# A change to a kernel

A Trainium2 kernel in raw Bass. Each change is traced through the code before it is run; then its result is given, and at the end why.

## The inputs

From the reference program:

~~~python
D_MODEL = 1024
BATCH = 1
SEQ = 512
DEPTH = 2
HEAD_DIM = 64
N_EVEN = (DEPTH + 1) // 2
N_ODD = DEPTH // 2
NORM_EPS = 1e-6
D_FF = ((8 * D_MODEL // 3 + 255) // 256) * 256
POOL_WINDOWS = (2, 4, 8, 16)
POOL_GROUPS = len(POOL_WINDOWS)
POOL_WIDTH = D_MODEL // 4
POOL_GC = POOL_WIDTH // POOL_GROUPS
ATTN_Q_HEADS = (3 * D_MODEL // 4) // HEAD_DIM
ATTN_KV_HEADS = ATTN_Q_HEADS // 3
GQA_GROUP = ATTN_Q_HEADS // ATTN_KV_HEADS
WINDOW = 128
ATTN_BLOCK = 128
ROPE_THETA = 10000.0
EVEN_IN = POOL_WIDTH + (ATTN_Q_HEADS + 2 * ATTN_KV_HEADS) * HEAD_DIM
EVEN_MIX = POOL_WIDTH + ATTN_Q_HEADS * HEAD_DIM
CONV_CH = D_MODEL // 2
CONV_K = 31
SSM_INNER = D_MODEL
SSM_HEAD_DIM = 64
SSM_HEADS = SSM_INNER // SSM_HEAD_DIM
SSM_GROUPS = 4
SSM_STATE = 128
SSM_CONV = 4
SSM_CHUNK = 128
SSM_XBC = SSM_INNER + 2 * SSM_GROUPS * SSM_STATE
ODD_IN = 2 * CONV_CH + SSM_INNER + SSM_XBC + 2 * SSM_HEADS
ODD_MIX = CONV_CH + SSM_INNER
GRID_W = 64
Q_BLOCK = 128
EPS = 1e-6
def setup_inputs(seed=0):
    out = dict(first_inputs(seed))
    for name, value in second_inputs(seed + 1).items():
        if name != "x":
            out[name + "_2"] = value
    return out
def setup_inputs(seed=0):
    import zlib
    import numpy as np
    out = dict(_drawn_inputs(seed))
    spreads = {}
    factors = {'ev_sink': 8.0,
     'cv_ln_b': 4.383,
     'ssm_conv_b': 2.782,
     'q_norm_g_2': 7.412,
     'k_norm_g_2': 7.501,
     'q_a_norm_g_2': 5.779}
    for name, (base, spread) in spreads.items():
        noise = np.random.default_rng([zlib.crc32(name.encode()), seed]).standard_normal(out[name].shape)
        drawn = base * np.exp(spread * noise) if base else spread * noise
        out[name] = jnp.asarray(drawn.astype(out[name].dtype))
    for name, factor in factors.items():
        out[name] = (out[name] * factor).astype(out[name].dtype)
    return out
~~~

## The kernel

This version passes the check below. Parts that the changes do not touch are left out, as marked.

~~~python
from contextlib import ExitStack
import concourse.bass as bass
import numpy as np
from concourse import mybir
P = 128
S = 512
D = 1024
KD = D // P
F = 2816
NF = F // P
EPS = 1e-6
RING = 6
# ... lines 13 to 19 stand in the diff
FIRST = OPEN + WHOLE
SUM_K, FACTOR_K = 0, 4
DOWN = (8, 8, 6)
ACCS = 5
STAT, SPREAD = 5, 6
TURNED, HEADS = 5, (4, 7)
BEHIND = 3
F2 = 4096
NH = F2 // 2 // P
HD = 64
NEG = -1e30
POOL_W, Q_HEADS, KV_HEADS = 256, 12, 4
EVEN_PAIRS = [(0, 3), (1, 4), (2, 5), (6, 9), (7, 10), (8, 11)]
EVEN_ORDER = [("lin", 0), ("lin", 1), ("lin", 2), ("lin", 3), ("lin", 4), ("rot", 2), ("rot", 3)]
for _i in range(5, 10):
    EVEN_ORDER += [("lin", _i)] + ([("grp", (_i - 7) // 2)] if _i in (7, 9) else []) + [("rot", _i - 1)]
EVEN_ORDER += [("val", 0), ("rot", 9), ("val", 1), ("turn", 0), ("turn", 1)]
# ... lines 37 to 41 left out
QR, KR = 3, 2
RAWS = 5
# ... lines 44 to 48 left out
class Counts:
# ... lines 50 to 62 left out
    def at(self, name):
        return self.marks.get(name, 0)
# ... lines 65 to 71 left out
    def add(self, name, n):
        self.marks[name] = self.at(name) + n
# ... lines 74 to 82 left out
def build(nc, t, stop=99):
    with ExitStack() as ctx:
# ... lines 85 to 96 left out
        w_raw, = over("w_lo", ("w_raw", [P, RING, 1024], F32))
        w_lo = sb("w_lo", [P, RING, 1024], F32R)
        w_hi = sb("w_hi", [P, RING, 1024], F32R)
# ... lines 100 to 128 left out
        o_cb, o_y = over("hh", *[(n + "_", s, d) for n, s, d in odd_fixed], ("o_cb", [P, 2, 4, S], F32),
                         ("o_y", [P, KD, S], F32))[-2:]
# ... lines 131 to 133 left out
        mid2 = [("b_qk", [P, RAWS, S], F32), ("b_va", [P, S], F32), ("b_rot", [P, P], F32), ("gap2", [P, 2 * S - P], F32)]
# ... lines 135 to 142 left out
        hh2, hl2, y_b = over("hh", ("hh2", [P, NH, S], F32R), ("hl2", [P, NH, S], F32R), ("y_b", [P, KD, S], F32))
# ... lines 144 to 147 left out
        bank = [ctx.enter_context(nc.psum_tensor(f"bank{i}", [P, S], F32)) for i in range(8)]
        gains_loaded, x_loaded = sem("gains_loaded"), [sem(f"x_loaded{i}") for i in range(PIECES)]
        pool_made, dve_made = sem("pool_made"), sem("dve_made")
        w_loaded = [sem(f"w_loaded{i}") for i in range(RING)]
# ... lines 152 to 156 left out
        x_ready, x_squared = sem("x_ready"), sem("x_squared")
        squares_added, c_added = sem("squares_added"), sem("c_added")
        squares_summed, std_ready = sem("squares_summed"), sem("std_ready")
# ... lines 160 to 179 left out
        up_done, rstd2_ready, cn_ready = sem("up_done"), sem("rstd2_ready"), sem("cn_ready")
# ... lines 181 to 190 left out
        def half(h):
            return slice(h * HALF, (h + 1) * HALF)
        def load(sp, g, src):
            if g >= RING:
                sp.wait_ge(blocks_done, block_done(g - RING))
            sp.dma_start(w_raw[:, g % RING, 0:src.shape[1]], src).then_inc(w_loaded[g % RING], 16)
        def round_to(act, n):
            for g in range(rounded[0], min(n, len(widths))):
                act.wait_ge(w_loaded[g % RING], (g // RING + 1) * 16)
                act.activation(w_hi[:, g % RING, 0:widths[g]], w_raw[:, g % RING, 0:widths[g]], ACT.Copy)\
                   .then_inc(w_rounded, 1)
                rounded[0] = g + 1
        def round_ahead(act, g):
            round_to(act, g + AHEAD + 1)
        def rest_block(pool, g):
            slot, width = g % RING, widths[g]
            pool.wait_ge(w_rounded, g + 1)
            for at in range(0, width, PIECE):
                part = slice(at, min(at + PIECE, width))
                ins = pool.tensor_tensor(w_lo[:, slot, part], w_raw[:, slot, part], w_hi[:, slot, part].bitcast(F32), ALU.subtract)
            ins.then_inc(w_rest, 1)
        def three(pe, out, slot, k, hi, lo, first, last):
            wh, wl = w_hi[:, slot, k * P:(k + 1) * P], w_lo[:, slot, k * P:(k + 1) * P]
            pe.matmul(out, wh, hi, start=first, stop=False)
            pe.matmul(out, wh, lo, start=False, stop=False)
            return pe.matmul(out, wl, hi, start=False, stop=last)
        def products(pe, out, slot, hi, lo, first, last):
            for k in range(len(hi)):
                mm = three(pe, out, slot, k, hi[k], lo[k], first and k == 0, last and k == len(hi) - 1)
            mm.then_inc(blocks_done, 1)
        def sum_squares(pe, src, first, mean=0, to=STAT):
            for n in range(4):
                mm = pe.matmul(bank[to][:, n:n + 1], src[:, n * P:(n + 1) * P], meancol[:, mean:mean + 1],
                               start=first and n == 0, stop=True, skip_group_check=True)
            mm.then_inc(squares_summed, 1)
        def spread(pe, c, to=SPREAD):
# ... lines 227 to 230 left out
        def std(act, c, n, source=STAT):
            act.wait_ge(squares_summed, c.squares + n)
            act.activation(stat[:, 0, 0:4], bank[source][:, 0:4], ACT.Sqrt, bias=EPS).then_inc(std_ready, 1)
        def rstd(dve, c):
            dve.wait_ge(std_ready, c.at("std") + 1)
            dve.reciprocal(stat[:, 1, 0:4], stat[:, 0, 0:4]).then_inc(rstd_ready, 1)
            dve.wait_ge(spread_ready, c.norms + 1)
        def post_sums_pe(pe, e, h):
            pe.wait_ge(sum_used, 2 + e.sums)
            pe.wait_ge(y_squared, e.at("ysq") - 1 + h)
            for n in (2 * h, 2 * h + 1):
                tok = slice(n * P, (n + 1) * P)
# ... lines 243 to 257 left out
        def post_rstd_dve(dve, e, h):
            dve.wait_ge(std_ready, e.at("std") + 1 + h)
            dve.reciprocal(stat[:, 1, 2 * h:2 * h + 2], stat[:, 0, 2 * h:2 * h + 2]).then_inc(rstd_ready, 1)
        def post_end(c):
            c.norms += 2
            c.add("std", 2)
            c.squares += 2
        def tail_pe(pe, k, e, parts):
            T, g = k.tiles, k.blocks
            for h in range(2):
                pe.wait_ge(acc_drained, acc_free(T + h))
                n = 0
                for b, (hi, lo) in enumerate(parts):
                    if h == 0:
                        pe.wait_ge(w_rest, g + b + 1)
                    for q in range(len(hi)):
# ... lines 274 to 277 left out
                        mm = three(pe, bank[(T + h) % ACCS][:, 0:HALF], (g + b) % RING, q, hi[q][:, half(h)], lo[q][:, half(h)],
# ... lines 279 to 283 left out
                    mm.then_inc(half_done, 1)
            k.tiles += 2
            k.blocks += len(parts)
        def tail_square_act(act, c, e, h, y=None):
            if y is not None:
                act.wait_ge(acc_drained, drained(e.tiles - 2 + h))
                src = y[:, KD - 1, half(h)]
            else:
                act.wait_ge(*((half_done, e.at("half")) if h == 0 else (blocks_done, block_done(e.blocks - 1))))
                src = bank[(e.tiles - 2 + h) % ACCS][:, 0:HALF]
            act.activation(sq[:, 1, half(h)], src, ACT.Square).then_inc(y_squared, 1)
        def tail_copy_dve(dve, e, h, y, added):
            src = bank[(e.tiles - 2 + h) % ACCS][:, 0:HALF]
            if added:
                dve.wait_ge(*((half_done, e.at("half")) if h == 0 else (blocks_done, block_done(e.blocks - 1))))
                dve.tensor_tensor(y[:, KD - 1, half(h)], y[:, KD - 1, half(h)], src, ALU.add).then_inc(acc_drained, 1)
# ... lines 300 to 306 stand in the diff
            def scaled(i):
                h, k = divmod(i, KD)
                if i % KD == 0:
                    dve.wait_ge(spread_ready, e.norms + 1 + h)
                if i >= 4:
                    dve.wait_ge(x_ready, e.xr + i - 3)
                at[i] = ch.step(dve.scalar_tensor_tensor(
                    out=tmp[:, i // 2 % 2, half(i % 2)], in0=y[:, k, half(h)], scalar=gains[:, gain, k:k + 1],
                    in1=bank[SPREAD + h][:, 0:HALF], op0=ALU.mult, op1=ALU.mult))
            scaled(0)
            for i in range(2 * KD):
                h, k = divmod(i, KD)
# ... lines 319 to 327 stand in the diff
                    scaled(i + 1)
                for j in lows(i):
                    low(j)
        def lows(i):
            return [j for j in (i - 1, i) if j >= 0 and (j < i) == (j % KD < KD - 1)]
        def pre_dve(dve, ch, e, gain, prev):
            c = e.copy()
            if prev is not None:
                post_end(c)
            def low(i):
                h, k = divmod(i, KD)
                dve.wait_ge(xh_ready, c.xn + i + 1)
                dve.scalar_tensor_tensor(out=xl[:, k, half(h)], in0=x[:, k, half(h)], scalar=gains[:, gain, k:k + 1],
                                         in1=xh[:, k, half(h)].bitcast(F32), op0=ALU.mult, op1=ALU.subtract)\
                   .then_inc(xl_ready, 1)
            if prev is None:
                for i in range(2 * KD):
                    low(i)
            else:
                grow_dve(dve, ch, e, *prev, low)
            dve.wait_ge(x_squared, c.at("sq") + 2 * KD)
            for k in range(1, KD):
                ins = dve.tensor_tensor(sqsum[:], work[:, 0, :] if k == 1 else sqsum[:], work[:, k, :], ALU.add)
                if k < KD - 1:
                    ch.link(ins)
                else:
# ... lines 354 to 360 stand in the diff
                post_std_act(act, e, 0)
                post_end(c)
            else:
                act.wait_ge(gains_loaded, 16)
            for i in range(2 * KD):
                h, k = divmod(i, KD)
                if first:
                    act.wait_ge(x_loaded[i // (2 * KD // PIECES)], 16)
                else:
                    act.wait_ge(x_ready, e.xr + i + 1)
# ... lines 371 to 386 stand in the diff
            c = e.copy()
            if not first:
                post_end(c)
            for j in range(OPEN):
                pe.wait_ge(acc_drained, acc_free(T + j))
            pe.wait_ge(w_rest, B + OPEN - (1 if late else 0))
            def high(i, tiles):
                h, k = divmod(i, KD)
                for j in tiles:
                    out, slot = bank[(T + j) % ACCS][:, half(h)], (B + j) % RING
                    pe.matmul(out, w_hi[:, slot, k * P:(k + 1) * P], xh[:, k, half(h)], start=k == 0, stop=False)
                    pe.matmul(out, w_lo[:, slot, k * P:(k + 1) * P], xh[:, k, half(h)], start=False, stop=False)
            def low(i, tiles):
                h, k = divmod(i, KD)
                pe.wait_ge(xl_ready, c.xn + i + 1)
                for j in tiles:
                    out, slot = bank[(T + j) % ACCS][:, half(h)], (B + j) % RING
# ... lines 404 to 406 left out
            for i in range(2 * KD):
                if i == SUMS_B and not first:
                    post_sums_pe(pe, e, 1)
                if i == SPREAD_B and not first:
                    post_spread_pe(pe, e, 1)
                many = OPEN - 1 if i < late else OPEN
                if late and i == late:
                    pe.wait_ge(w_rest, B + OPEN)
                    for j in range(late):
                        high(j, (OPEN - 1,))
                        if j < late - 1:
                            low(j, (OPEN - 1,))
                pe.wait_ge(xh_ready, c.xn + i + 1)
                high(i, range(many))
                for j in lows(i):
                    low(j, range(many))
            for j in range(OPEN, FIRST):
                pe.wait_ge(acc_drained, acc_free(T + j))
                pe.wait_ge(w_rest, B + j + 1)
                for k in range(KD):
                    if j == FIRST - 1 and k == SUM_K:
                        pe.wait_ge(x_added, c.at("xadd") + 1)
                        sum_squares(pe, sqsum, True)
                    if j == FIRST - 1 and k == FACTOR_K:
                        spread(pe, c)
                    mm = three(pe, bank[(T + j) % ACCS][:], (B + j) % RING, k, xh[:, k, :], xl[:, k, :], k == 0, k == KD - 1)
                mm.then_inc(blocks_done, 1)
            if FACTOR_K == KD:
                spread(pe, c)
        def pre_end(c, first):
            if not first:
# ... lines 438 to 440 left out
            c.add("std", 1)
# ... lines 442 to 445 left out
        def square(act, c, k, src):
            if k >= 2:
                act.wait_ge(squares_added, c.at("added") + max(1, k - 2))
            act.activation(sq[:, k % 2, :], src[:, k, :], ACT.Square).then_inc(x_squared, 1)
        def add_squares(pool, c, n=KD):
            for k in range(1, n):
                pool.wait_ge(x_squared, c.at("sq") + k + 1)
                if k >= 2:
                    pool.wait_ge(squares_added, c.at("added") + k - 1)
                pool.tensor_tensor(sqsum[:], sq[:, 0, :] if k == 1 else sqsum[:], sq[:, k % 2, :], ALU.add)\
                    .then_inc(squares_added, 1)
        def norm_dve(dve, c, src, gain):
            rstd(dve, c)
            def scaled(k):
                if k >= 2:
                    dve.wait_ge(xl_ready, c.xn + k - 1)
                dve.scalar_tensor_tensor(
                    out=tmp[:, k % 2, :], in0=src[:, k, :], scalar=gain(k),
# ... lines 464 to 469 left out
                dve.tensor_tensor(xl[:, k, :], tmp[:, k % 2, :], xh[:, k, :].bitcast(F32), ALU.subtract)\
                   .then_inc(xl_ready, 1)
            dve.wait_ge(xl_ready, c.xn + KD)
        def norm_end(c):
            c.norms += 1
            c.add("std", 1)
            c.add("sq", KD)
            c.add("added", KD - 1)
            c.squares += 1
            c.xn += KD
            c.add("xnr", KD)
        def y_act(act, c, m, y):
            act.wait_ge(sum_used, c.sums + m + 1)
            act.wait_ge(acc_drained, drained(c.tiles + m))
            act.activation(sq[:, m % 2, :], y[:, m, :], ACT.Square).then_inc(y_squared, 1)
# ... lines 485 to 491 stand in the diff
            dve.tensor_copy(y[:, m, :], bank[(c.tiles + m) % ACCS][:]).then_inc(acc_drained, 1)
        def y_sum(dve, c, m):
            dve.wait_ge(y_squared, c.at("ysq") + m + 1)
            dve.wait_ge(sum_used, 2 + c.sums + m)
            dve.tensor_tensor(sqsum[:], sqsum[:], sq[:, m % 2, :], ALU.add).then_inc(sum_used, 1)
        def out_end(c):
            c.tiles += KD + 1
            c.sums += KD - 1
            c.add("ysq", KD + 1)
            c.add("half", 1)
        def ffn_sp(sp, c, i):
            g = c.blocks
            for j in range(2 * NF):
                load(sp, g + j, t["ffn_up"][i, j])
            g += 2 * NF
# ... lines 507 to 509 left out
        def ffn_pe(pe, c, e):
            B, T = c.blocks, c.tiles
            for j in range(FIRST, 2 * NF):
                pe.wait_ge(acc_drained, acc_free(T + j))
                pe.wait_ge(w_rest, B + j + 1)
                products(pe, bank[(T + j) % ACCS][:], (B + j) % RING, *xs_of(xh, xl, KD), True, True)
# ... lines 516 to 526 left out
        def ffn_act(act, c, e):
            B, T, H = c.blocks, c.tiles, c.hidden
# ... lines 529 to 538 left out
        def ffn_dve(dve, ch, c):
            B, T, H = c.blocks, c.tiles, c.hidden
# ... lines 541 to 562 left out
        def stream_sp(sp, g, arr, n, at=None, then=None):
# ... lines 564 to 570 left out
        def xs_of(hi, lo, n, first=0):
            return [hi[:, first + k, :] for k in range(n)], [lo[:, first + k, :] for k in range(n)]
        def take_block(pe, c):
# ... lines 574 to 576 left out
            return g % RING
# ... lines 578 to 583 left out
        def out_pe(pe, c, e, parts, first=0):
            for m in range(first, KD - 1):
# ... lines 586 to 588 left out
        def out_act(act, c, nblk, g0, y, done=0):
            load_sqrt(act)
            for m in range(KD - 1):
                for b in range(nblk):
                    if nblk * m + b >= done:
                        round_to(act, min(g0 + nblk * m + b + AHEAD + 1, g0 + nblk * (KD - 1) + RING))
                y_act(act, c, m, y)
            tail_act(act, c, g0 + nblk * KD - 1, nblk)
        def out_dve(dve, ch, c, nblk, g0, y):
            y_begin(dve, ch)
            for m in range(KD - 1):
                dve.wait_ge(blocks_done, block_done(g0 + nblk * m + nblk - 1))
# ... lines 601 to 725 left out
        def even_units():
            units = []
            for j, pair in enumerate(EVEN_PAIRS):
                keys = pair[0] // 3 // 2
                for n in range(NB):
                    lo, hi = max(n - 1, 0), min(n + 1, NB - 1)
                    halves = (slice(0, HD), slice(HD, P))
# ... lines 733 to 742 left out
        def even_sp(sp, c):
# ... lines 744 to 749 left out
            stream_sp(sp, c.blocks, t["ev_in"], 12, RING - 1, tables)
# ... lines 751 to 759 left out
        def even_pe(pe, c, e):
            k = Counts()
            k.blocks = c.blocks + FIRST
            for n, (kind, i) in list(enumerate(EVEN_ORDER))[FIRST:]:
# ... lines 764 to 773 left out
                elif kind == "rot":
# ... lines 775 to 786 left out
            B, T = c.blocks + 12, c.tiles + len(EVEN_ORDER)
            def columns_of(ks):
                for q in ks:
                    for m in range(OPEN):
                        mm = three(pe, bank[(T + m) % ACCS][:], (B + m) % RING, q, m_hi[:, q, :], m_lo[:, q, :],
# ... lines 792 to 805 left out
        def even_act(act, c):
            g = c.blocks
            for n, (kind, i) in enumerate(EVEN_ORDER):
                if kind in ("lin", "val"):
                    if n >= FIRST:
# ... lines 811 to 822 left out
        def even_dve(dve, ch, c):
# ... lines 824 to 833 left out
            def pools(i):
# ... lines 835 to 838 left out
                rows = slice(HD, P) if i == 0 else slice(0, P)
# ... lines 840 to 846 left out
            for n, (kind, i) in enumerate(EVEN_ORDER):
# ... lines 848 to 860 left out
                elif kind == "rot":
# ... lines 862 to 869 left out
                elif kind == "grp":
                    side += 1
                    dve.wait_ge(side_done, side)
                    dve.wait_ge(rotated, sum(k == "rot" for k, _ in EVEN_ORDER[:n]))
# ... lines 874 to 898 left out
        def odd_sp(sp, c):
# ... lines 900 to 903 left out
            stream_sp(sp, c.blocks, t["od_in"], ODD_LINS, RING - 1, tables)
# ... lines 905 to 908 left out
        def odd_pool(pool, c):
# ... lines 910 to 927 left out
            k.add("added", CONV_T - 1)
            for n in range(2 * KD):
                if n == RING:
# ... lines 931 to 943 left out
        def odd_end(c):
# ... lines 945 to 948 left out
            c.add("std", 1)
            c.squares += 2
            c.add("sq", CONV_T)
            c.add("added", CONV_T - 1)
# ... lines 953 to 956 left out
        def odd_pe(pe, c, e):
            k = c.copy()
            k.blocks += FIRST
            for n in range(FIRST, LAST):
# ... lines 961 to 964 left out
            for n in range(4):
                tok = slice(n * P, (n + 1) * P)
# ... lines 967 to 982 left out
            for s in range(n + 2):
# ... lines 984 to 996 left out
                elif s == LN_AT + 2:
                    spread(pe, k, 1)
                    k.norms += 1
                elif s == LN_AT + 10:
                    pe.wait_ge(squares_added, c.at("added") + CONV_T - 1)
                    sum_squares(pe, sqsum, True, 1, 0)
                elif s == LN_AT + 13:
                    spread(pe, k, 1)
# ... lines 1005 to 1017 left out
                if 0 <= s - 2 < n:
                    head, st = units[s - 2]
                    half, pair = slice(head % 2 * HD, (head % 2 + 1) * HD), head // 2
# ... lines 1021 to 1023 left out
                    out, cols = bank[2 + pair % 2], slice(head * HD, (head + 1) * HD)
# ... lines 1025 to 1030 left out
            k.add("added", CONV_T - 1)
            B, T = c.blocks + ODD_LINS, T + 9
# ... lines 1033 to 1035 left out
            for k4 in range(CONV_T):
                pe.wait_ge(g_split, k4 + 1)
                if k4 == 2:
                    pe.wait_ge(squares_added, k.at("added") + KD - 1)
                    sum_squares(pe, sqsum, True)
                for m in range(2):
                    three(pe, bank[(T + m) % ACCS][:], (B + 2 * m) % RING, k4, g_hi[:, k4, :], g_lo[:, k4, :], k4 == 0, False)
            spread(pe, k)
            for k8 in range(KD):
                pe.wait_ge(xl_ready, c.xn + k8 + 1)
                for m in range(2):
                    b, at = divmod(CONV_T + k8, 8)
                    mm = three(pe, bank[(T + m) % ACCS][:], (B + 2 * m + b) % RING, at, xh[:, k8, :], xl[:, k8, :],
# ... lines 1049 to 1054 left out
        def odd_act(act, c):
            act.wait_ge(odd_loaded, 32)
            act.activation(o_a[:, 0:1], o_small[0:32, ALOG:ALOG + 1], ACT.Exp).then_inc(a_ready, 1)
            B, T = c.blocks, c.tiles
# ... lines 1059 to 1082 left out
            y_k.add("added", CONV_T - 1)
            y_k.add("std", 1)
# ... lines 1085 to 1088 left out
            for s, (head, st) in enumerate(ssm_units()):
# ... lines 1090 to 1106 left out
                elif s == LN_AT + 11:
                    std(act, c, 2, 0)
# ... lines 1109 to 1121 left out
            std(act, y_k, 1)
# ... lines 1123 to 1126 left out
            out_act(act, k, 2, B + LAST, o_y, 1)
        def odd_dve(dve, ch, c):
            B, T = c.blocks, c.tiles
# ... lines 1130 to 1138 left out
            last = {}
            def tap():
# ... lines 1141 to 1143 left out
                if i in last:
                    dve.wait_ge(dve_step, last[i])
                last[i] = ch.step(conv(dve, i, j))
# ... lines 1147 to 1242 left out
            for s in range(n + 3):
# ... lines 1244 to 1251 left out
                elif s == LN_AT + 12:
                    dve.wait_ge(std_ready, c.at("std") + 1)
# ... lines 1254 to 1279 left out
                                             in1=bank[2 + j % 2][:], op0=ALU.mult, op1=ALU.add).then_inc(pair_read, 1)
                    dve.wait_ge(pair_read, j + 1)
                    dve.tensor_tensor(o_x[:, j, :], o_x[:, j, :], o_z[:, j, :], ALU.mult).then_inc(gated, 1)
            for i in range(CONV_T):
                dve.wait_ge(g_rounded, i + 1)
                dve.tensor_tensor(g_lo[:, i, :], tmp[:, i % 2, :], g_hi[:, i, :].bitcast(F32), ALU.subtract)\
                   .then_inc(g_split, 1)
            dve.wait_ge(g_split, CONV_T)
            dve.wait_ge(gated, KD)
            k.norms += 2
            k.add("std", 1)
            norm_dve(dve, k, o_x, lambda j: o_small[:, NG + j:NG + j + 1])
            k.tiles = T2 + 9
            out_dve(dve, ch, k, 2, B + LAST, o_y)
        COS_A, SIN_A, COS_B, SIN_B, ROT_A, ROT_B = 0, S, 2 * S, 3 * S, 4 * S, 4 * S + P
        NORMS2 = [("cq", i) for i in range(QR)] + [("kv", i) for i in range(KR)] + [("qk", i) for i in (4, 0, 1, 2, 3)]
# ... lines 1296 to 1302 stand in the diff
        ORDER2 += [("upn", 2), ("upn", 3)] + [("kn", i) for i in range(4)] + [("vb", i) for i in range(4)]
        STEPS2 = ("sum", "add")
        TILES2 = [item for item in ORDER2 if item[0] not in STEPS2]
        UPS2 = [item for item in ORDER2 if item[0] in ("upr", "upn")]
        ROTS2 = [item for item in ORDER2 if item[0] in ("rot", "rotkr", "rotup")]
        SIDES2 = 3 + 1
        UP_TILES = (2, 2, 2)
        def mix2_blocks():
            return [1024] * len(LINS2) + [n * QR * P for n in UP_TILES] + [1024, 1024] + [1024] * (3 * KD) + [1024] * KD
        def grouped_units():
            halves = (slice(0, HD), slice(HD, P))
            return [dict(q=[[b_qk[half, j, n * P:(n + 1) * P]] for half in halves], k=[[b_qk[half, 4, :]] for half in halves],
                         keys=S, col=8 * j + 2 * n, n=n, nsink=None, masks=[],
                         v=[[b_va[:, m * P + half.start:m * P + half.stop] for m in range(4)] for half in halves],
                         hi=ya_hi[:, j, :], lo=ya_lo[:, j, :])
                    for j in range(4) for n in range(4)]
        def latent_units():
            halves = (slice(0, HD), slice(HD, P))
            quarters = [slice(32 * i, 32 * i + 32) for i in range(4)]
# ... lines 1322 to 1329 left out
        def mix2_sp(sp, c, i):
            def tables():
                sp.wait_ge(blocks_done, block_done(c.blocks - 1))
                sp.dma_start(b_tab[:], t["tab_b"]).then_inc(tables_loaded, 16)
                sp.dma_start(b_small[:], t["b_small"][i]).then_inc(tables_loaded, 16)
            g = c.blocks
            stream_sp(sp, g, t["b_in"][i], len(LINS2), RING - 1, tables)
            g += len(LINS2)
            w = QR * P
            for b, n in enumerate(UP_TILES):
                load(sp, g + b, t["b_up"][i][:, 2 * b * w:(2 * b + n) * w])
            g += 3
            stream_sp(sp, g, t["b_kv"][i], 2)
            stream_sp(sp, g + 2, t["b_gates"][i], 3 * KD)
            stream_sp(sp, g + 2 + 3 * KD, t["b_out"][i], KD)
        def mix2_end(c):
            c.blocks += len(mix2_blocks())
            c.tiles += len(TILES2)
            c.add("side", SIDES2 + len(ROTS2))
            c.add("rotated", len(ROTS2))
            c.add("sq", len(NORMS2))
            c.squares += GQ + 4
            c.add("std", 3)
            c.add("rstd2", 3)
            c.xn += QR + KR
            attend_end(c, grouped_units())
            attend_end(c, latent_units())
            c.tiles += 4 * KD
            c.add("tables", 1)
            out_end(c)
        def stat_cols(i):
            return slice(8 * i, 8 * i + 8) if i < RAWS else slice(8 * RAWS + 4 * (i - RAWS), 8 * RAWS + 4 * (i - RAWS) + 4)
        def b_sq(q):
            return work[:, 3 + q % 5, :]
        b_vt = work[:, 1, :]
        ROOTS2 = {KV: slice(8 * RAWS, 48), GK: slice(32, 8 * RAWS), GQ + 3: slice(0, 32)}
        def rotated_tile(kind, i):
            if kind == "rotkr":
                return b_kr[:], ("kr", 0)
            if kind == "rotup":
                return b_qr[:, i, :], ("upr", i)
            return b_qk[:, i, :], ("qk", i) if i < 4 else ("spread", i)
        def mix2_pe(pe, c, e):
            k = c.copy()
            k.blocks += FIRST
            kn_slot = vb_slot = None
            def sums(s):
                if s < GK:
                    pe.wait_ge(c_added, 2 * c.at("tables") + s + 1)
                    src, col, mean = b_sq(0 if s == CQ else QR), stat_cols(RAWS + s).start, 2 + s
                else:
                    q = QR + KR + s - GK
                    pe.wait_ge(x_squared, c.at("sq") + q + 1)
                    src, col = b_sq(q), stat_cols(NORMS2[q][1]).start
                for n in range(4):
                    tok = slice(n * P, (n + 1) * P)
                    if s < GK:
# ... lines 1387 to 1393 left out
            for kind, i in ORDER2:
                if kind == "sum":
                    sums(i)
                if kind in STEPS2:
                    continue
                n += 1
                tile = c.tiles + n
                out = bank[tile % ACCS][:]
                if kind in ("qk", "cq", "kv", "kr", "va"):
                    if n >= FIRST:
                        project(pe, k, tile, [xs_of(xh, xl, KD)])
                elif kind == "turn":
                    pe.wait_ge(acc_drained, acc_free(tile))
                    pe.wait_ge(acc_drained, drained(c.tiles + TILES2.index(("va", 0))))
                    for m in range(4):
                        mm = pe.transpose(out[:, m * P:(m + 1) * P], b_vt[:, m * P:(m + 1) * P], ident[:])
                    mm.then_inc(side_done, 1)
                elif kind == "spread":
                    pe.wait_ge(acc_drained, acc_free(tile))
                    pe.wait_ge(rstd2_ready, c.at("rstd2") + (2 if i < RAWS else 1))
                    col = stat_cols(i).start
                    for m in range(4):
                        many = 2 if i < RAWS else 1
                        for half in range(many):
                            r = stat[:, 0, col + many * m + half:col + many * m + half + 1].to_broadcast([P, P // many])
                            rows = slice(half * HD, (half + 1) * HD) if many == 2 else slice(0, P)
                            mm = pe.matmul(out[rows, m * P:(m + 1) * P], r, ident[:], start=True, stop=True)
                    mm.then_inc(side_done, 1)
                elif kind in ("rot", "rotkr", "rotup"):
                    src, made = rotated_tile(kind, i)
                    turn = b_rot[:] if kind == "rot" and i < 4 else b_tab[:, ROT_A:ROT_A + P] if kind == "rot" else \
                        b_tab[:, ROT_B:ROT_B + P]
                    pe.wait_ge(acc_drained, acc_free(tile))
                    pe.wait_ge(acc_drained, drained(c.tiles + TILES2.index(made)))
                    pe.wait_ge(tables_loaded, 48 + 32 * (c.at("tables") + 1))
                    pe.matmul(out, turn, src, start=True, stop=True).then_inc(side_done, 1)
                elif kind in ("upr", "upn"):
                    u = UPS2.index((kind, i))
# ... lines 1432 to 1454 left out
                else:
# ... lines 1456 to 1458 left out
                    tok = slice(i * P, (i + 1) * P)
# ... lines 1460 to 1494 left out
        def mix2_act(act, c, layer):
# ... lines 1496 to 1498 left out
            for kind, i in ORDER2:
                if kind == "sum" and i in ROOTS2:
                    act.wait_ge(squares_summed, c.squares + i + 1)
                    act.activation(stat[:, 0, ROOTS2[i]], bank[STAT][:, ROOTS2[i]], ACT.Sqrt, bias=EPS).then_inc(std_ready, 1)
# ... lines 1503 to 1508 left out
                if kind in ("qk", "cq", "kv"):
                    q = NORMS2.index((kind, i))
                    act.wait_ge(acc_drained, drained(T + n))
                    if q >= 5:
                        act.wait_ge(squares_summed, c.squares + max(q - 5 - KR, KV) + 1)
                    dst = b_qk[:, i, :] if kind == "qk" else c_raw[:, i if kind == "cq" else QR + i, :]
                    act.activation(b_sq(q), dst, ACT.Square).then_inc(x_squared, 1)
                elif kind == "spread" and i >= RAWS:
                    for q in range(QR if i == RAWS else KR):
                        j = q if i == RAWS else QR + q
                        if q == (QR if i == RAWS else KR) - 1:
                            act.wait_ge(acc_drained, drained(T + n))
                        else:
                            act.wait_ge(cn_ready, (QR + KR - 2) * c.at("tables") + (q if i == RAWS else QR - 1 + q) + 1)
# ... lines 1523 to 1540 left out
        def mix2_dve(dve, ch, c):
            T, B, L = c.tiles, c.blocks, c.at("tables")
            side, rots = c.at("side"), c.at("rotated")
            dve.wait_ge(tables_loaded, 48 + 32 * (L + 1))
            xn = c.xn
            n, lins = -1, 0
            for kind, i in ORDER2:
                if kind == "add":
                    first, many = (0, QR) if i == CQ else (QR, KR)
                    dve.wait_ge(x_squared, c.at("sq") + first + many)
                    for q in range(first + 1, first + many):
                        ins = dve.tensor_tensor(b_sq(first), b_sq(first), b_sq(q), ALU.add)
                        if q < first + many - 1:
                            ch.link(ins)
                    ins.then_inc(c_added, 1)
                if kind == "sum":
                    if i in ROOTS2:
                        dve.wait_ge(std_ready, c.at("std") + 1 + list(ROOTS2).index(i))
                        dve.reciprocal(stat[:, 0, ROOTS2[i]], stat[:, 0, ROOTS2[i]]).then_inc(rstd2_ready, 1)
                    if i == GQ + 3:
                        dve.wait_ge(rstd2_ready, c.at("rstd2") + 3)
                        ch.link(dve.tensor_scalar(stat[:, 1, 8:40], stat[:, 0, 0:32], -HD ** -0.5, None, ALU.mult))
                        ch.link(dve.tensor_scalar(stat[:, 0, 0:32], stat[:, 0, 0:32], HD ** -0.5, None, ALU.mult))
                if kind in STEPS2:
                    continue
                n += 1
                src = bank[(T + n) % ACCS]
                if (kind, i) in LINS2:
                    dve.wait_ge(blocks_done, block_done(B + lins))
                    lins += 1
                if (kind, i) == ("qk", 4):
                    ch.link(dve.tensor_scalar(b_rot[:], b_tab[:, ROT_A:ROT_A + P], b_small[:, 0:1], None, ALU.mult))
                if kind == "qk":
                    dve.tensor_tensor(b_qk[:, i, :], src[:], factor, ALU.mult).then_inc(acc_drained, 1)
                elif kind in ("cq", "kv"):
                    dve.tensor_tensor(c_raw[:, i if kind == "cq" else QR + i, :], src[:], factor, ALU.mult)\
                       .then_inc(acc_drained, 1)
                elif kind == "kr":
                    dve.tensor_tensor(b_kr[:], src[:], factor, ALU.mult).then_inc(acc_drained, 1)
                elif kind == "va":
# ... lines 1581 to 1585 left out
                elif kind == "spread" and i < RAWS:
# ... lines 1587 to 1590 left out
                elif kind == "spread":
                    side += 1
                    dve.wait_ge(side_done, side)
                    many = QR if i == RAWS else KR
                    for q in range(many):
                        j = q if i == RAWS else QR + q
# ... lines 1597 to 1605 left out
                elif kind in ("rot", "rotkr", "rotup"):
                    side, rots = side + 1, rots + 1
                    dst, _ = rotated_tile(kind, i)
                    cos, sin = (COS_A, SIN_A) if kind == "rot" else (COS_B, SIN_B)
# ... lines 1610 to 1612 left out
                    if kind == "rot" and i < 4:
                        dve.wait_ge(x_squared, c.at("sq") + NORMS2.index(("qk", i)) + 1)
# ... lines 1615 to 1619 left out
                elif kind in ("upr", "upn"):
# ... lines 1621 to 1623 left out
                    else:
                        dve.wait_ge(up_done, 9 * L + u // 2 + 1)
                    dve.tensor_copy(b_qr[:, i, :] if kind == "upr" else b_qn[:, i, :], src[:]).then_inc(acc_drained, 1)
                elif kind == "kn":
                    if i == 3:
                        dve.wait_ge(blocks_done, block_done(B + len(LINS2) + 3))
                    else:
                        dve.wait_ge(up_done, 9 * L + 3 + i + 1)
                    dve.tensor_copy(b_kn[:, i, :], src[:]).then_inc(acc_drained, 1)
                elif kind == "vb":
                    if i == 3:
                        dve.wait_ge(blocks_done, block_done(B + len(LINS2) + 4))
                    else:
                        dve.wait_ge(up_done, 9 * L + 6 + i + 1)
# ... lines 1638 to 1641 left out
            G, g = KD * L, B + len(LINS2) + 5
# ... lines 1643 to 1670 left out
        def ffn2_pe(pe, c, e):
            k = c.copy()
            for part in range(2):
                for j in range(FIRST * (1 - part), NH):
# ... lines 1675 to 1686 left out
        def ffn2_act(act, c, e):
            B, T, H = c.blocks, c.tiles, c.hidden
# ... lines 1689 to 1705 left out
            out_act(act, k, 2, B, y_b)
        def ffn2_dve(dve, ch, c):
            B, T, H = c.blocks, c.tiles, c.hidden
            for part in range(2):
# ... lines 1710 to 1723 left out
                for m in range(KD - part):
                    dve.wait_ge(blocks_done, block_done(B + 2 * m + 1))
                    if part == 0:
                        dve.tensor_copy(y_b[:, m, :], bank[(T + m) % ACCS][:]).then_inc(acc_drained, 1)
                    else:
                        dve.tensor_tensor(y_b[:, m, :], y_b[:, m, :], bank[(T + m) % ACCS][:], ALU.add)\
# ... lines 1730 to 1733 left out
        PHASES = [("ffn", 0), ("even", 0), ("ffn", 1), ("ffn", 2), ("odd", 0), ("ffn", 3),
                  ("mix2", 0), ("ffn2", 0), ("mix2", 1), ("ffn2", 1)][:stop]
        for kind, _ in PHASES:
            widths.extend({"ffn": [1024] * (2 * NF) + [n * P for n in DOWN] * KD,
                           "even": [1024] * 20,
                           "odd": [1024] * ODD_LINS + [1024, 512] * KD,
                           "mix2": mix2_blocks(),
                           "ffn2": [1024] * (2 * (NH + 2 * KD))}[kind])
        ROWS = {("ffn", 0): 0, ("even", 0): 2, ("ffn", 1): 4, ("ffn", 2): 6, ("odd", 0): 8, ("ffn", 3): 10,
                ("mix2", 0): 12, ("ffn2", 0): 14, ("mix2", 1): 16, ("ffn2", 1): 18}
        END = {"ffn": ffn_end, "even": even_end, "odd": odd_end, "mix2": mix2_end, "ffn2": ffn2_end}
# ... lines 1745 to 1749 left out
        def _(sp):
            c = Counts()
            sp.dma_start(gains[:], t["gains"]).then_inc(gains_loaded, 16)
            for n, (kind, i) in enumerate(PHASES):
# ... lines 1754 to 1756 left out
                elif kind == "even":
                    even_sp(sp, c)
                elif kind == "odd":
                    odd_sp(sp, c)
                elif kind == "mix2":
# ... lines 1762 to 1771 left out
        def _(pool):
# ... lines 1773 to 1777 left out
            for n, (kind, i) in enumerate(PHASES):
                pre_end(c, n == 0)
                e = ended(kind, c)
                if kind == "odd":
                    odd_pool(pool, c)
                elif kind in ("even", "mix2"):
                    before = 12 + AHEAD if kind == "even" else len(LINS2) + 4 + AHEAD
                    stream_pool(pool, c.blocks, before)
                    attend_pool(pool, c, even_units() if kind == "even" else grouped_units() + latent_units())
# ... lines 1787 to 1791 left out
        def _(pe):
# ... lines 1793 to 1795 left out
            for n, (kind, i) in enumerate(PHASES):
                pre_pe(pe, c, n == 0, LATE if OPEN > 3 and (n == 0 or PHASES[n - 1][0] == "ffn") else 0)
# ... lines 1798 to 1801 left out
                elif kind == "even":
                    even_pe(pe, c, e)
                elif kind == "odd":
                    odd_pe(pe, c, e)
                elif kind == "mix2":
                    mix2_pe(pe, c, e)
                else:
                    ffn2_pe(pe, c, e)
                c = e
            post_sums_pe(pe, c, 1)
            post_spread_pe(pe, c, 1)
        @block.scalar
        def _(act):
            c = Counts()
            for i in range(PIECES):
                h, q = divmod(i, PIECES // 2)
                piece = slice(q * KD // 2, (q + 1) * KD // 2)
                act.dma_start(x[:, piece, half(h)], t["x"][:, piece, half(h)]).then_inc(x_loaded[i], 16)
# ... lines 1820 to 1826 stand in the diff
                    ffn_act(act, c, e)
                elif kind == "even":
                    even_act(act, c)
                elif kind == "odd":
                    odd_act(act, c)
                elif kind == "mix2":
                    mix2_act(act, c, i)
                else:
                    ffn2_act(act, c, e)
                prev = y_b if kind == "ffn2" else None
                c = e
            tail_square_act(act, c, c, 0, prev)
            post_std_act(act, c, 0)
            tail_square_act(act, c, c, 1, prev)
            post_std_act(act, c, 1)
        @block.vector
        def _(dve):
# ... lines 1844 to 1852 left out
            dve.memset(meancol[HD:P, 5:6], 1.0 / HD).then_inc(dve_made, 1)
            dve.wait_ge(gains_loaded, 16)
            for r in (1, 5, 7, 11):
                ch.link(dve.tensor_scalar(gains[:, r, :], gains[:, r, :], 0.5, None, ALU.mult))
            prev = None
            for n, (kind, i) in enumerate(PHASES):
                pre_dve(dve, ch, c, ROWS[kind, i], prev)
                pre_end(c, n == 0)
                if kind == "ffn":
                    ffn_dve(dve, ch, c)
                elif kind == "even":
                    even_dve(dve, ch, c)
                elif kind == "odd":
                    odd_dve(dve, ch, c)
                elif kind == "mix2":
                    mix2_dve(dve, ch, c)
# ... lines 1869 to 1875 stand in the diff
    return np.ascontiguousarray(w.reshape(K // P, P, N // P, P).transpose(2, 1, 0, 3).reshape(N // P, P, K))
def columns(v):
    return v.reshape(-1, P).T
def even_table():
    f = np.float32
    inv = (f(1.0) / (f(10000.0) ** (np.arange(0, HD, 2, dtype=f) / f(HD)))).astype(f)
    ang = (inv[np.arange(P) % 32][:, None] * np.arange(S, dtype=f)[None]).astype(f)
    q, j = np.arange(P)[:, None], np.arange(P)[None]
    mask = np.concatenate([np.where(j >= q, 0, NEG), np.zeros((P, P)), np.where(j <= q, 0, NEG)], 1)
    s = np.arange(S)
    inv_count = np.stack([1.0 / (np.clip(s + w - w // 2, 0, S) - np.clip(s - w // 2, 0, S)) for w in (2, 4, 8, 16)])
    pool = np.concatenate([np.repeat(inv_count[0:2], HD, 0), np.repeat(inv_count[2:4], HD, 0)], 1)
    return np.concatenate([np.cos(ang), np.sin(ang), mask, pool, rotation(P, HD)], 1).astype(f)
def rotation(n, width, first=0):
    r = np.zeros((n, n), np.float32)
    for p in range(first, n):
        low = (p - first) % width < width // 2
        r[p + (width // 2 if low else -width // 2), p] = -1 if low else 1
# ... lines 1894 to 1905 left out
def lay_out(a):
# ... lines 1907 to 1923 left out
    for g in range(4):
        half = slice(g % 2 * HD, g % 2 * HD + HD)
# ... lines 1926 to 1986 left out
~~~

## The check

Each version is built for the chip and then run in the instruction-level simulator with its race detector on. The run must end, and the outputs must be finite and agree with the reference within bounds. A version can fail by a data race, a semaphore race, a deadlock, NaN or inf, wrong values, a read of memory that it has not written, or a refusal by the build. The simulator fills memory that was never written with NaN and refuses most reads of bytes that still belong to an earlier tile.

## Change 1, to the kernel above

~~~diff
--- before.py
+++ after.py
@@ -13,7 +13,8 @@
 AHEAD = 5
 HALF = S // 2
 SUMS_AT, SPREAD_AT = 9, 16
-SUMS_B, SPREAD_B, LATE = 5, 7, 3
+SUMS_B, SPREAD_B, LATE = 1, 3, 3
+SHORT = ("even", "mix2")
 PIECES = 4
 PIECE = 256
 OPEN, WHOLE = 3, 2
@@ -300,7 +301,7 @@
             else:
                 dve.wait_ge(y_squared, e.at("ysq") - 1 + h)
                 dve.tensor_copy(y[:, KD - 1, half(h)], src).then_inc(acc_drained, 1)
-        def grow_dve(dve, ch, e, gain, y, added, low):
+        def grow_dve(dve, ch, e, gain, y, added, short, low):
             tail_copy_dve(dve, e, 0, y, added)
             post_rstd_dve(dve, e, 0)
             at = {}
@@ -319,9 +320,9 @@
                 dve.wait_ge(dve_step, at[i])
                 dve.tensor_tensor(x[:, k, half(h)], x[:, k, half(h)], tmp[:, i // 2 % 2, half(i % 2)], ALU.add)\
                    .then_inc(x_ready, 1)
-                if i == (3 if added else 5):
+                if i == (3 if added or short else 5):
                     tail_copy_dve(dve, e, 1, y, added)
-                if i == 6:
+                if i == (5 if short else 6):
                     post_rstd_dve(dve, e, 1)
                     dve.wait_ge(acc_drained, drained(e.tiles - 1))
                 if i + 1 < 2 * KD:
@@ -354,7 +355,7 @@
                     ins.then_inc(x_added, 1)
             rstd(dve, c)
             ch.link(dve.tensor_copy(factor, bank[SPREAD][:]))
-        def pre_act(act, e, gain, first, y=None):
+        def pre_act(act, e, gain, first, y=None, short=False):
             c, L = e.copy(), e.blocks
             if not first:
                 tail_square_act(act, c, e, 0, y)
@@ -371,16 +372,17 @@
                 act.activation(xh[:, k, half(h)], x[:, k, half(h)], ACT.Copy, scale=gains[:, gain, k:k + 1])\
                    .then_inc(xh_ready, 1)
                 act.activation(work[:, k, half(h)], x[:, k, half(h)], ACT.Square).then_inc(x_squared, 1)
-                if i == 3 and not first:
+                if i == (1 if short else 3) and not first:
                     tail_square_act(act, c, e, 1, y)
-                if i == 5 and not first:
+                if i == (3 if short else 5) and not first:
                     post_std_act(act, e, 1)
                 if i == 1:
                     round_to(act, L + OPEN)
                 if i == KD:
+                    round_to(act, L + (FIRST if first else FIRST - 1))
+                if i == 2 * KD - 3:
                     round_to(act, L + FIRST)
-                if i == KD + 4:
-                    round_to(act, L + RING)
+            round_to(act, L + RING)
             std(act, c, 1)
         def pre_pe(pe, e, first, late):
             B, T = e.blocks, e.tiles
@@ -485,7 +487,7 @@
         def load_sqrt(act):
             act.activation(red[:, 0, 11:12], meancol[:, 0:1], ACT.Sqrt)
         def tail_act(act, c, last, nblk):
-            round_to(act, last + 1 + min(RING - nblk, FIRST))
+            round_to(act, last + 1 + min(RING - nblk, FIRST - 1))
             act.wait_ge(sum_used, c.sums + KD)
         def y_dve(dve, c, m, blk):
             dve.wait_ge(blocks_done, block_done(blk))
@@ -1296,7 +1298,7 @@
         LINS2 = NORMS2 + [("kr", 0), ("va", 0)]
         CQ, KV, GK, GQ = 0, 1, 2, 3
         ORDER2 = NORMS2[:5] + [("add", CQ), ("add", KV), ("qk", 4), ("qk", 0), ("sum", CQ), ("sum", KV)]
-        ORDER2 += [("qk", 1), ("spread", RAWS), ("spread", RAWS + 1), ("sum", GK), ("rot", 0)]
+        ORDER2 += [("sum", GK), ("qk", 1), ("spread", RAWS), ("spread", RAWS + 1), ("rot", 0)]
         ORDER2 += [("qk", 2), ("spread", 4), ("sum", GQ), ("rot", 1), ("qk", 3), ("rot", 4), ("sum", GQ + 1)]
         ORDER2 += [("kr", 0), ("sum", GQ + 2), ("rot", 2), ("va", 0), ("sum", GQ + 3), ("rotkr", 0)]
         ORDER2 += [("upr", 0), ("rot", 3), ("upr", 1), ("turn", 0), ("upn", 0), ("rotup", 0), ("upn", 1), ("rotup", 1)]
@@ -1820,7 +1822,7 @@
             round_to(act, 3)
             prev = None
             for n, (kind, i) in enumerate(PHASES):
-                pre_act(act, c, ROWS[kind, i], n == 0, prev)
+                pre_act(act, c, ROWS[kind, i], n == 0, prev, n > 0 and PHASES[n - 1][0] in SHORT)
                 pre_end(c, n == 0)
                 e = ended(kind, c)
                 if kind == "ffn":
@@ -1869,7 +1871,7 @@
                 else:
                     ffn2_dve(dve, ch, c)
                 END[kind](c)
-                prev = ROWS[kind, i] + 1, {"odd": o_y, "ffn2": y_b}.get(kind, y), kind == "ffn2"
+                prev = ROWS[kind, i] + 1, {"odd": o_y, "ffn2": y_b}.get(kind, y), kind == "ffn2", kind in SHORT
             grow_dve(dve, ch, c, *prev, lambda i: None)
 def tiles_of(w):
     K, N = w.shape
~~~

### Trace

1. Hunks in order.
- Constants: `SUMS_B, SPREAD_B` go from 5, 7 to 1, 3, and `SHORT = ("even", "mix2")` is new. This touches PE's use of banks 5 and 7.
- `grow_dve`: new argument `short`. The second tail copy comes at i = 3 for added or short, otherwise 5. The second reciprocal comes at i = 5 for short, otherwise 6.
- `pre_act`: the second tail square and root move to i = 1 and 3 when short. Rounding becomes L+4 (L+5 for the first phase) at i = 8, L+5 at i = 13 and L+6 after the loop.
- `tail_act`: the rounding cap goes from FIRST to FIRST - 1.
- `ORDER2`: `("sum", GK)` moves from after `("spread", RAWS + 1)` to before `("qk", 1)`. This touches bank 5, `squares_summed`, `std_ready` and `rstd2_ready`.
- Both callers pass `short`, taken from the previous phase's kind.

2. Can PE at i = 1 and i = 3 deadlock after a phase that is not short?
- PE at i = 1 waits in `post_sums_pe` for `y_squared >= e.at("ysq")`. ACT gives it after its i = 3, which needs `x_ready` of e.xr+4.
- DVE produces x at 0..3 from the first half's spread, which `tail_pe` must have issued (its lines 274 to 277 are left out). DVE's `low` calls need only `xh_ready`, from ACT.
- `lows(0)` is empty and `lows(1)` is [0], so PE's i = 0 does not wait on `xl_ready`.
- PE at i = 3 then needs the second reciprocal, which DVE issues at i = 6. That needs `std_ready` from ACT after i = 5, and the root needs PE's sums from i = 1, already issued.
- DVE first needs the second spread at `scaled(8)`, called at i = 7, by which time PE has what it waits for. The chain is acyclic.

3. The same for short.
- ACT squares after i = 1, waiting `blocks_done` for the last block. DVE copies after i = 3, waiting `y_squared`.
- ACT takes the root after i = 3, and DVE inverts at i = 5 after `dve.wait_ge(std_ready, e.at("std") + 1 + h)`. Every producer is earlier in its own queue.
- For ffn2, `added` is True and `short` is False. DVE copies at i = 3, and ACT's wait for `drained(e.tiles - 1)` comes after its xh for i = 3. No cycle there either.

4. Do the earlier second-half sums meet ACT's first-half root in bank 5? ACT issues `post_std_act(act, e, 0)` before the second tail square, and ScalarE is strict FIFO. PE waits for that square's `y_squared`, so the root is behind it. The second spread goes to bank SPREAD+1 = 7 while DVE reads bank 6. Those are different banks.

5. Rounding.
- `FIRST` is 5 and `RING` is 6. `tail_act` rounds 4, 4 or 3 blocks ahead for nblk 1, 2 or 3.
- PE's opening tiles need `w_rest` B+3, which `round_to(act, L + OPEN)` at i = 1 covers at the latest. Tile 3 needs B+4 (rounded at i = 8) and tile 4 needs B+5 (rounded at i = 13).
- Block L+5 loads into the slot of L-1, after `blocks_done` for L-1, which belongs to the previous phase. ACT then reaches `std(act, c, 1)`, whose sums PE issues at tile 4 after `w_rest` B+5. Everything it needs has been rounded, so no wait is circular.

6. Now `ORDER2`. The new sequence is cq0-2, kv0-1, add CQ, add KV, qk4, qk0, sum CQ, sum KV, sum GK, qk1, spread 5, spread 6, rot 0. `TILES2` drops the sums, so tile numbers are unchanged.

Does sum GK deadlock?
- GK = 2 gives q = 5, so PE waits `x_squared >= sq + 6`, which is ACT's square of qk4.
- That square waits `squares_summed >= squares + max(5-5-2, 1) + 1 = squares + 2`, the sums CQ and KV. PE issues both first.
- ACT's GK root waits squares+3 and DVE's GK reciprocal waits std+2. Both stand in matching order.
- Spread 5 wants rstd2+1 and spread 4 wants rstd2+2, both satisfiable. There is no deadlock, and the GK data is squared before it is read.

7. Does sum GK in bank 5 meet another engine's access to bank 5?
- Its columns are `stat_cols(4)`, from 32, and the 128 output partitions cover every quadrant.
- ACT at sum KV reads `bank[STAT][:, 40:48]` for `ROOTS2[KV]`. The bytes are disjoint from GK's, but bank and quadrants are the same.
- Before the change, PE between sum KV and sum GK passed `("spread", RAWS)` with `pe.wait_ge(rstd2_ready, c.at("rstd2") + 1)`. That count comes from DVE's KV reciprocal, which waits ACT's `std_ready`. The wait therefore ordered the KV root before PE's GK writes.

8. What orders them now?
- PE goes straight from sum KV to sum GK, and its only wait is `x_squared >= sq + 6`.
- On ACT the order is square qk4 (the sixth), square qk0 (the seventh), then the Sqrt of 40:48. The sixth square precedes the root on ACT's queue, so its count says nothing about the root having finished.
- Lines 1387 to 1393 of `sums` are left out. The printed waits all stand above the token loop, and these lines lie inside and after it. No printed wait covers the root.

9. Can they overlap in time?
- PE begins GK when the qk4 square ends. ACT still has the qk0 square over 512 columns, about 186 + 427 ns, and then the root.
- GK takes at least four fp32 matmuls, each with a 128-column stationary load. More are likely, since its eight columns are per head half. Weight rounding may also stand between on ACT.
- The gap is of the same order as PE's work, so overlap is possible, and nothing excludes it on every schedule.

10. Is a bank clash at disjoint columns a fault? The Trainium skill's page "PSUM — Partial Sum Buffer" says a TensorE write and a ScalarE read on one bank and quadrant collide even at disjoint columns. It tells authors to guard by bank and quadrant, not by address. The kernel respects this elsewhere: `tail_copy_dve` waits `y_squared` before reading a bank that ACT is also only reading.

11. Are the later sums affected? Sum GQ follows spread 4, which waits rstd2+2 and so orders the GK root before it. Sums GQ+1 to GQ+3 have no root between them. Only the pair from step 8 is open, and it recurs in both mix2 layers.

12. Weighing. The tail moves, the rounding and the `short` plumbing close without a cycle. The one fault found is PE's GK sums in bank 5 against ACT's KV root, which lost their order when the spread wait moved behind the sum. The forecast is a data race of the PSUM bank kind, first in mix2 layer 0. What remains uncertain is whether the detector counts disjoint columns of one bank, and whether the left-out lines hold a wait.

Verdict before the run: it fails with a data race (chance of passing: 33 in 100).

### Result

The version failed with a data race.

~~~text
PsumBankConflict: PSUM bank conflict (core 0): PE WRITE(bank5) and the earlier Activation READ(bank5) both use PSUM bank 5, partitions 0-31, and nothing orders them: the earlier instruction is Activation instruction #1174 and engine PE is only synchronized with Activation instructions through #1171.
Prior Instruction I-25776 : ACT Activation wait:S[squares_summed]>=24 out=[dt.float32@stat_set+40:[[96, 128], [1, 8]]] in=[dt.float32@bank5_set+40:[[512, 128], [1, 8]], 0.000001, 1, 0] func=ActivationFunctionType.Sqrt  update:S[std_ready]++1
Current Instruction I-15460 :  PE Matmult wait:S[x_squared]>=130 out=[dt.float32@bank5_set+32:[[512, 128], [1, 2]]] in=[dt.float32@meancol_set+4:[[6, 128], [1, 2]], dt.float32@work_set+1536:[[4096, 128], [1, 128]]] start_tensor_calc=False stop_tensor_calc=True tile_size=(128, 128) tile_position=(0, 0) 
~~~

## Trying a fix

Step 8 found it: Activation #1174 is the KV root reading `bank5_set+40`; PE's GK matmul writes `bank5_set+32` after only `x_squared>=130`, which synchronizes it through #1171. GK needs the `rstd2_ready` count formerly supplied by spread RAWS; step 11's orders cover the later sums.

~~~diff
--- before.py
+++ after.py
@@ -1383,4 +1383,6 @@
                     q = QR + KR + s - GK
                     pe.wait_ge(x_squared, c.at("sq") + q + 1)
+                    if s == GK:
+                        pe.wait_ge(rstd2_ready, c.at("rstd2") + 1)
                     src, col = b_sq(q), stat_cols(NORMS2[q][1]).start
                 for n in range(4):
~~~

DVE's KV reciprocal follows ACT's KV root through `std_ready`, so its `rstd2_ready` count orders the bank 5 read before PE's GK writes. The reciprocal needs only products and sums that PE issued earlier, so the wait closes no cycle. `ORDER2` keeps its new order. The remaining risk is a later fault, as the short tail after mix2 and the ffn2 tail had not run when the first fault stopped the check. Chance of passing: 87 in 100.

The patched version passed the check.

The run confirms that the added wait orders PE's GK sums behind ACT's KV root; it was not run on a chip. It cures the fault and keeps every line of change 1. "GK needs the `rstd2_ready` count" is too strong: `std_ready` at `c.at("std") + 1` names the root itself. The patch also holds the GK sums behind DVE's KV reciprocal, which the fault does not ask for. "needs only products and sums" leaves out ACT's squares and root.

## Why change 1 failed

The deciding rule is in the Trainium skill's page "PSUM — Partial Sum Buffer": two engines on one bank and quadrant conflict even at disjoint columns. Before the change the wait of `("spread", RAWS)`, placed between the two sums, kept them apart. The page measured such a collision on trn2 giving error 1004 and mostly wrong data for the reader, so on a chip the run would be expected to end in that error, with a root that may be wrong, whenever the two overlap.

The trace in hindsight. The forecast was right. Step 8 decided it, and step 7 named the lost wait. One side remark is wrong: step 9 calls more than four matmuls likely, but the message shows one GK matmul writing two columns (`[1, 2]`), so four token blocks fill the eight columns with four matmuls. The verdict does not rest on it. Step 9's claim that overlap is possible is an estimate of times, not run. Step 8 left lines 1387 to 1393 open; the message settles that they hold no ordering with the root. It also settles step 12's doubt whether disjoint columns count. Step 12's "first in mix2 layer 0" likely holds: 130 - 6 = 124 fits 7 × 16 squares, 4 for the convolution and 8 for the odd norm, with some of those counts in left-out lines. The failing run stopped there, so it did not settle steps 2 to 6 on deadlock for the later phases. The patched version keeps every line of change 1 and ran to its end, which supports steps 2 to 5 directly, and step 6 with one more wait on PE before sum GK.

To carry over. When a PSUM write is moved ahead of an instruction whose wait it relied on, check each other engine's last access to the same bank and quadrant, disjoint columns included. A count raised by an earlier instruction of that engine does not cover a later read.
